# A change to a kernel

A Trainium2 kernel in raw Bass. Each change is traced through the code before it is run; then its result is given, and at the end why.

## The inputs

From the reference program:

~~~python
D_MODEL = 1024
BATCH = 1
SEQ = 256
DEPTH = 1
GRID_W = 64
CTX_LEN = 256
N_HEADS = 8
N_KV_HEADS = 2
HEAD_DIM = 128
ROPE_THETA = 10000.0
Q_BLOCK = 128
CONV_DIM = 512
CONV_WIDTH = 31
FFN_DIM = 2816
FFN_CONV_WIDTH = 3
EPS = 1e-6
Q_DIM = N_HEADS * HEAD_DIM
KV_DIM = N_KV_HEADS * HEAD_DIM
IN_DIM = Q_DIM + 2 * KV_DIM + 2 * CONV_DIM + 2 * D_MODEL
SPLITS = (Q_DIM, Q_DIM + KV_DIM, Q_DIM + 2 * KV_DIM, Q_DIM + 2 * KV_DIM + 2 * CONV_DIM)
CHUNK = 64
HEAD_DIM_2 = 64
H_SB = 8
H_CH = 8
W_SB = H_SB * HEAD_DIM_2
W_CH = H_CH * HEAD_DIM_2
MIX_WIDTH = W_SB + W_CH
LOOKBACK = 8
BAND = (LOOKBACK + 1) * CHUNK
REL_CLIP = 128
D_FF = 2816
PLE_DIM = 256
NEG_INF = -1e30
_drawn_inputs = setup_inputs
def setup_inputs(seed=0):
    out = dict(first_inputs(seed))
    for name, value in second_inputs(seed + 1).items():
        if name != "x":
            out[name + "_2"] = value
    return out
def setup_inputs(seed=0):
    import zlib
    import numpy as np
    out = dict(_drawn_inputs(seed))
    spreads = {}
    factors = {'ctx': 3.254,
     'norm1_g': 8.0,
     'q_norm_g': 8.0,
     'k_norm_g': 8.0,
     'conv_dw_b': 6.132,
     'conv_ln_g': 23.648,
     'conv_ln_b': 23.872,
     'norm2_g': 6.739,
     'ffn_dw_b': 8.0,
     'rel_bias_2': 7.431,
     'g_ffn2_pre_2': 2.803,
     'g_ffn2_post_2': 4.09,
     'g_ple_post_2': 3.073}
    for name, (base, spread) in spreads.items():
        noise = np.random.default_rng([zlib.crc32(name.encode()), seed]).standard_normal(out[name].shape)
        drawn = base * np.exp(spread * noise) if base else spread * noise
        out[name] = __import__('jax').numpy.asarray(drawn.astype(out[name].dtype))
    for name, factor in factors.items():
        out[name] = (out[name] * factor).astype(out[name].dtype)
    return out
~~~

## The kernel

This version passes the check below. Parts that the changes do not touch are left out, as marked.

~~~python
from contextlib import ExitStack
import numpy as np
import concourse.bass as bass
from concourse import mybir
P = 128
D = 1024
KD = D // P
T = 256
TT = T // P
HD = 128
NH = 8
NKV = 2
# ... lines 13 to 17 left out
KF = F // P
# ... lines 19 to 23 left out
CH = 2048
NR = 4
# ... lines 26 to 37 left out
for _name, _rows in VROWS:
# ... lines 39 to 48 left out
for _h in range(NH):
# ... lines 50 to 53 left out
    if _h == 6:
        STAGES.append(("ln_bc", 0, 1))
    _turn = []
    for _ in range(MOD_PER_HEAD[_h]):
        _block, _k = MOD_BLOCKS[1 + len(MOD_AT) // KD], len(MOD_AT) % KD
        MOD_AT.append((_h, _block, _k))
        _turn.append((f"{_block}.{_k}", 1, int(_k == KD - 1)))
    _big = (f"g{_h + 1}", 1, 1) if _h + 1 < NH else ("convout0", 1, 2)
    STAGES += [_big] + _turn if _h == 4 else _turn + [_big]
    if _h == 5:
        STAGES.append(("ln_var", 0, 1))
# ... lines 65 to 68 left out
STAGES += [("wout", 4, 4), ("up0", 22, 22), ("down0", 11, 4), ("up1", 22, 22), ("down1", 11, 4)]
STAGES += [("qa", 2, 2), ("ka", 2, 2), ("va", 2, 2), ("qb", 2, 2), ("stick0", 0, 1), ("kb", 2, 2),
           ("vb", 2, 2), ("stick1", 0, 1), ("band0", 0, 1), ("band1", 0, 1), ("wout2", 4, 4),
           ("up2", 22, 22), ("proj", 1, 0), ("down2", 11, 4), ("gate", 4, 4)]
STREAM = [(_name, _j) for _name, _nc, _ in STAGES for _j in range(_nc)]
_ahead = ["g1", "g2"] + [f"g{_h}" for _h in range(3, NH)] + ["convout0", "convout1", "attnout0"]
_at = STREAM.index(("g0", 0)) + 1
STREAM = [_c for _c in STREAM if _c[0] not in _ahead and not _c[0].startswith("mod")]
_heads = [(_name, 0) for _name in _ahead[:2]]
# ... lines 78 to 80 left out
POS = {_chunk: _c for _c, _chunk in enumerate(STREAM)}
SPLIT, ACC, BANK = {}, {}, []
_s = _free = 0
for _name, _nc, _na in STAGES:
    SPLIT[_name], ACC[_name] = _s, len(BANK)
# ... lines 86 to 92 stand in the diff
    for _ in range(_na):
        BANK.append(_free)
        _free = (_free + 1) % _banks
N_SPLIT = _s
MOD_DONE = {_block: max(_h for _h, _b, _ in MOD_AT if _b == _block) for _block in MOD_BLOCKS[1:]}
MOD_N = {"modB": KD + 1, "modC": KD + 2}
# ... lines 99 to 109 stand in the diff
        _per = _nc // _runs
        if _name == "proj":
            _u += 1
            USED.append(("chunk_used", _u))
        elif _name in TOKEN_STAGES:
            if _j % _per == _per - 1:
                USED.append(("acc_ready", ACC[_name] + _na // _runs * (_j // _per + 1)))
            else:
                _u += 1
                USED.append(("chunk_used", _u))
        else:
            USED.append(("acc_ready", ACC[_name] + _na // _nc * (_j + 1)))
# ... lines 122 to 126 left out
for _name in MOD_BLOCKS[1:]:
    FREED[MOD_ACC[_name]] = ("mod_out", MOD_N[_name])
_freed("q", "q_norm", 1)
_freed("kv", "q_norm", 5)
# ... lines 131 to 148 left out
for _n, _name in enumerate(("down1", "wout2", "down2")):
    _freed(_name, "f_y", 4 * _n + 1)
for _n, _name in enumerate(("qa", "ka", "qb", "kb")):
# ... lines 152 to 158 left out
for _name in ("wout", "down0", "down1", "wout2", "down2", "gate"):
# ... lines 160 to 167 left out
SOURCE = {"q": [wide("w_in", 2 * r) for r in range(4)],
          "kv": [deep("w_in", 4 * r, NH * HD) for r in range(2)],
          "u": [square("w_in", U0 + CD * h + 256 * j) for j in range(2) for h in range(2)],
          "wout": [wide("w_out", 2 * r) for r in range(4)],
          "qa": [square("w_in_2", 256 * j) for j in range(2)],
          "ka": [square("w_in_2", W2 + 256 * j) for j in range(2)],
          "va": [deep("w_in_2", 4 * r, 2 * W2) for r in range(2)],
          "qb": [square("w_in_2", 3 * W2 + 256 * j) for j in range(2)],
          "kb": [square("w_in_2", 4 * W2 + 256 * j) for j in range(2)],
          "vb": [deep("w_in_2", 4 * r, 5 * W2) for r in range(2)],
          "wout2": [wide("w_out_2", 2 * r) for r in range(4)],
          "proj": [wide("w_ple_proj_2", 0)],
          "gate": [wide("w_ple_gate_2", 2 * r) for r in range(4)]}
# ... lines 181 to 184 left out
for _b, _name in enumerate(MOD_BLOCKS[1:]):
    for _k in range(KD):
        SOURCE[f"{_name}.{_k}"] = [("w_mod", _k, 1, (_b + 1) * MB * MW, MB * MW)]
for _j in range(4):
    SOURCE[f"attnout{_j}"] = [square("w_attn_out", 256 * _j)]
for _n, (_gate, _up) in enumerate(((("w_up", 0), ("w_up", F)), (("w_ffn1_gate_2", 0), ("w_ffn1_up_2", 0)),
                                   (("w_ffn2_gate_2", 0), ("w_ffn2_up_2", 0)))):
    SOURCE[f"up{_n}"] = [square(w, c0 + 256 * _j) for _j in range(NPAIR) for w, c0 in (_gate, _up)]
# ... lines 193 to 199 stand in the diff
sc_ready nm_ready p_exp p_rec p_scaled pt_ps pt_done a_hi a_lo g_raw g_sig yb_done ya_done mg_full mg_hi mg_lo
diag g1b_done g2b_ps g2b_done res_y res1 res2 cv_act cv_dve glu_act h_full h_hi h_lo
fin_ss fin_ri fin_x f_ss f_ri f_y f_x fgain
qk2 v2 z_ps z_abs z_exp z_ln sp_raw sp_ready arg_ready a_raw a_ready stick_o
b_ps b_z b_exp b_tps b_t band_o mx_ss mx_ri mx_scaled
p_ps pt_hi pt_lo pw_done gate_s e_y out_y out_x dve_chain pool_chain out_done""".split()
def build(nc, a):
    ctx = ExitStack()
    with ctx:
        def sb(name, shape, dt=F32, where=ctx):
            return where.enter_context(nc.sbuf_tensor(name, shape, dt))
        raw = [sb(f"raw{i}", [P, CH]) for i in range(NR)]
        whi = [sb(f"whi{i}", [P, CH], F32R) for i in range(NR)]
        wlo = [sb(f"wlo{i}", [P, CH], F32R) for i in range(NR)]
        X = sb("X", [P, TT, D])
        XN = sb("XN", [P, TT, D])
        FULL = sb("FULL", [P, KD, T])
        xhi = sb("x_hi", [P, KD, T], F32R)
        xlo = sb("x_lo", [P, KD, T], F32R)
        consts = sb("consts", [P, C_END])
        vt = sb("vt", [P, 3, P])
        sct = sb("sct", [P, KD, 32])
        modv = sb("modv", [P, 16, 2])
        mod2 = sb("mod2", [P, 32])
        gainA = sb("gainA", [P, 3, KD])
# ... lines 225 to 263 left out
        acc = ctx.enter_context(nc.psum_tensor("acc", [P, NR, 512], F32))
# ... lines 265 to 267 left out
        landed = [ctx.enter_context(nc.semaphore(f"landed{i}")) for i in range(NR)]
# ... lines 269 to 278 left out
        def accb(i):
            return acc[:, BANK[i], :]
# ... lines 281 to 283 left out
        full2 = FULL[:, :, :].rearrange("p a b -> p (a b)")
        xn2 = XN[:, :, :].rearrange("p a b -> p (a b)")
        stream = a["stream"]
        kind = []
        mods = 0
        for name, j in STREAM:
# ... lines 290 to 295 stand in the diff
            else:
                kind.append(("lo_done", SPLIT[name] + j + 1))
        conv = XN[:, 1, :].rearrange("p (k n) -> p k n", k=KC)
        block = ctx.enter_context(nc.Block())
        @block.sync
        def _(sp):
            def slot_free(c):
                if c >= NR:
                    sem, value = kind[c - NR]
                    sp.wait_ge(s[sem], value)
            def ring(c):
                slot_free(c)
                sp.dma_start(raw[c % NR][:, :], stream[c, :, :]).then_inc(landed[c % NR], 16)
            def first_block(k):
                if k >= 4:
                    sp.wait_ge(s["moda_ps"], k - 3)
# ... lines 312 to 316 left out
            ring(POS["q", 0])
            first_block(1)
            first_block(2)
            ring(POS["q", 1])
            first_block(3)
            first_block(4)
            ring(POS["q", 2])
            first_block(5)
            first_block(6)
            ring(POS["q", 3])
# ... lines 327 to 331 left out
            for name, j in STREAM[POS["u", 2]:]:
# ... lines 333 to 338 left out
                def pair_load(j, q):
                    sp.dma_start(raw[(c0 + q) % NR][:, :].rearrange("p (a n) -> p a n", a=1),
                                 stream[bass.ds(c0 + 2 * j + q % 2, 1), :, :].rearrange("a p n -> p a n"))\
                        .then_inc(landed[(c0 + q) % NR], 16)
# ... lines 343 to 345 left out
                with sp.Fori(1, 5) as m:
                    for q in range(4):
                        sp.wait_ge(s["lo_done"], SPLIT[name] + 4 * m + q - NR + 1)
# ... lines 349 to 359 left out
        def _(pool):
# ... lines 361 to 388 left out
            for w, gat, factor in ((0, HD, float(HD) ** -0.5), (2, 0, 1.0)):
# ... lines 390 to 398 left out
                if factor != 1.0:
                    pool.tensor_scalar(rope[:, w:w + 2, :], rope[:, w:w + 2, :], factor, None, ALU.mult)\
                        .then_inc(s["tables"], 1)
# ... lines 402 to 444 left out
            pool.wait_ge(s["acc_ready"], ACC["down1"] + 4)
# ... lines 446 to 471 left out
        def _(pe):
            def chunk_ready(n):
                pe.wait_ge(s["lo_done"], n + 1)
# ... lines 475 to 479 left out
            def product(out, xh, xl, wh, wl, x_stationary, start, stop):
                if x_stationary:
                    pe.matmul(out, xh, wh, start=start, stop=False)
                    pe.matmul(out, xh, wl, start=False, stop=False)
                    return pe.matmul(out, xl, wh, start=False, stop=stop)
                pe.matmul(out, wh, xh, start=start, stop=False)
                pe.matmul(out, wh, xl, start=False, stop=False)
                return pe.matmul(out, wl, xh, start=False, stop=stop)
# ... lines 488 to 497 left out
            def tiles_stage(si, i, xh=xhi, xl=xlo, kt=KD, banks=1, n=None):
                chunk_ready(si)
                for b in range(banks):
                    bank_free(i + b)
                    mm = feature_tiles(si, i + b, xh, xl, kt, b, n)
                    mm.then_inc(s["acc_ready"], 1)
            def token_stage(si0, i0, chunks, kt, nb, stats, total, k_ready=None, x_wait=None):
# ... lines 505 to 508 left out
                def multiply(c, x, order):
                    w = [r[(si0 + c) % NR][:, :].rearrange("p (k n) -> p k n", k=kt) for r in (whi, wlo)]
                    xh, xl, t = stats[x]
                    for k, b in order:
# ... lines 513 to 518 left out
                        if kk == total - 1:
                            mm.then_inc(s["acc_ready"], 1)
# ... lines 521 to 526 left out
                for c in range(chunks - 2):
# ... lines 528 to 530 left out
                    mm.then_inc(s["chunk_used"], 1)
                ready(chunks - 2)
                for x in range(len(stats)):
                    tile_ready(x)
                    mm = multiply(chunks - 2, x, by_row)
                    if x == len(stats) - 1:
                        mm.then_inc(s["chunk_used"], 1)
# ... lines 538 to 540 left out
            def mod_chunk(block, k, c):
                i = MOD_ACC[block]
                pe.wait_ge(landed[c % NR], 16 * (c // NR + 1))
# ... lines 544 to 548 left out
                mm.then_inc(s["mod_used" if k < KD - 1 else "acc_ready"], 1)
# ... lines 550 to 563 left out
            def x_ready(n, b):
                pe.wait_ge(s["xlo"], 4 * (n - 1) + b + 1)
            x_tiles = [(xhi, xlo, 0), (xhi, xlo, 1)]
            def first_mod(k):
# ... lines 568 to 575 left out
                mm.then_inc(s["moda_ps"], 1)
# ... lines 577 to 583 left out
            def x_transposes(t):
                pe.wait_ge(s["xn_ready"], t + 1)
                for k in range(KD):
                    mm = pe.transpose(acc[:, k // 2, (k % 2) * T + t * P:(k % 2) * T + (t + 1) * P],
                                      XN[:, t, k * P:(k + 1) * P], ident)
# ... lines 589 to 608 stand in the diff
            first_mod(0)
            x_transposes(1)
            first_turn(0)
            first_mod(1)
            first_turn(1)
            for k in range(2, KD - 1):
# ... lines 615 to 617 left out
            first_mod(KD - 1)
            first_turn(KD - 1)
# ... lines 620 to 622 left out
            def rope_transposes(u):
                heads = 4 if u < 4 else 2
                pe.wait_ge(s["q_rot"], u + 1)
                if u >= 4:
                    pe.wait_ge(s["q_t"], u - 3)
                for h in range(heads):
# ... lines 629 to 634 stand in the diff
            pe.wait_ge(s["q_t"], 4)
            transpose_tokens(1, CTX)
            def before_tile(x):
                if x == 2:
                    x_ready(1, 3)
                elif x == 3:
                    rope_transposes(4)
                    rope_transposes(5)
            token_stage(SPLIT["kv"], ACC["kv"], 2, 4, 1, x_tiles + [(side_hi, side_lo, 0), (side_hi, side_lo, 1)], KD,
# ... lines 644 to 655 left out
            def prob_transposes(h):
                for t in range(TT):
# ... lines 658 to 660 left out
                    for k in range(4):
                        mm = pe.transpose(tp[:, 2 + t, k * P:(k + 1) * P], half(FULL, t)[:, k * P:(k + 1) * P], ident)
                    mm.then_inc(s["pt_ps"], 1)
            PT = FULL[:, 4:8, :]
            def values(h):
# ... lines 666 to 673 left out
                mm.then_inc(s["acc_ready"], 1)
            sq = QT[:, 0:4, :]
            def ln_mean():
# ... lines 677 to 681 left out
                mm.then_inc(s["acc_ready"], 1)
            def ln_var():
# ... lines 684 to 690 left out
                mm.then_inc(s["acc_ready"], 1)
            def ln_broadcast():
# ... lines 693 to 698 left out
                mm.then_inc(s["acc_ready"], 1)
# ... lines 700 to 733 left out
            for j in range(4):
                tiles_stage(SPLIT[f"attnout{j}"], ACC[f"attnout{j}"], side_hi, side_lo)
                if j == 1:
                    pe.wait_ge(s["diag"], 1)
                    for b in range(2):
                        bank_free(ACC["g1b"] + b)
                        pe.matmul(accb(ACC["g1b"] + b), negone, half(XN, 2 + b), start=True, stop=True)\
                            .then_inc(s["acc_ready"], 1)
            token_stage(SPLIT["wout"], ACC["wout"], 4, 2, 2, x_tiles, KD,
                        lambda c: pe.wait_ge(s["mg_lo"], c + 1))
            def ffn_up(n):
                si, i = SPLIT[f"up{n}"], ACC[f"up{n}"]
                def chunk(m, q, norm=None):
# ... lines 747 to 759 left out
                    mm.then_inc(s["acc_ready"], 1)
# ... lines 761 to 825 left out
            token_stage(SPLIT["va"], ACC["va"], 2, 4, 1, x_tiles, KD)
# ... lines 827 to 830 left out
            weigh_values(ACC["stick0"], lambda h: sp4[:, h, :], v2t[0], 0).then_inc(s["acc_ready"], 1)
# ... lines 832 to 834 left out
            token_stage(SPLIT["vb"], ACC["vb"], 2, 4, 1, x_tiles, KD)
            pe.wait_ge(s["a_ready"], 2)
            weigh_values(ACC["stick1"], lambda h: sp4[:, h, :], v2t[0], GH).then_inc(s["acc_ready"], 1)
# ... lines 838 to 852 left out
            def band_values(h):
# ... lines 854 to 862 left out
                if h % GH == GH - 1:
                    mm.then_inc(s["acc_ready"], 1)
# ... lines 865 to 881 left out
            token_stage(SPLIT["wout2"], ACC["wout2"], 4, 2, 2, x_tiles, KD, mixer_ready)
# ... lines 883 to 893 left out
            mm.then_inc(s["chunk_used"], 1)
# ... lines 895 to 903 left out
            def gate_products(t, b, c):
# ... lines 905 to 913 left out
                if c == 3:
                    mm.then_inc(s["acc_ready"], 1)
            gate_transposes(0)
            for c in range(4):
# ... lines 918 to 920 left out
                pe.wait_ge(s["xlo"], 4 * 6 + c + 1)
                for b in range(2):
                    gate_products(0, b, c)
            for b in range(2):
                for c in range(4):
                    if b == 0:
                        pe.wait_ge(s["xlo"], 4 * 7 + c + 1)
                    gate_products(1, b, c)
        @block.scalar
        def _(act):
            n_split = [0]
            def split(si_slot, raw_slot, landed_at, used):
                act.wait_ge(landed[raw_slot], landed_at)
                if used is not None:
                    act.wait_ge(s[used[0]], used[1])
                act.copy(whi[si_slot][:, :], raw[raw_slot][:, :]).then_inc(s["hi_done"], 1)
            chunk_of = [c for c, (what, _) in enumerate(kind) if what == "lo_done"]
            def splits_to(n):
                while n_split[0] < min(n, N_SPLIT):
                    si = n_split[0]
                    c = chunk_of[si]
                    split(si % NR, c % NR, 16 * (c // NR + 1), USED[si - NR] if si >= NR else None)
                    n_split[0] += 1
            def bank_ready(i):
                act.wait_ge(s["acc_ready"], i + 1)
            def x_hi(n, gain, shift, dst, banks=range(4)):
                for b in banks:
                    act.wait_ge(s["xt_ps"], 4 * n + b + 1)
                    if gain is None:
                        ins = act.copy(dst[:, 2 * b:2 * b + 2, :], tp[:, b, :].rearrange("p (k n) -> p k n", k=2))
                    else:
                        for k in (2 * b, 2 * b + 1):
                            ins = act.activation(dst[:, k, :], tp[:, b, (k % 2) * T:(k % 2 + 1) * T], ACT.Identity,
                                                 scale=gain[:, k:k + 1], bias=0.0 if shift is None else shift(k))
                    ins.then_inc(s["xhi"], 1)
            act.dma_start(consts[:, 0:C_FIRST], a["consts"][:, 0:C_FIRST]).then_inc(s["const_in"], 16)
            act.wait_ge(s["vec_in"], 16)
            act.wait_ge(s["sct_zero"], 1)
            act.activation(sct[:, :, 0], vec("c", 8), ACT.Silu)
            act.activation(sct[:, :, 1], vec("c_ctx", 8), ACT.Silu).then_inc(s["silu_c"], 1)
            for t in range(TT):
                act.wait_ge(s[f"x_in{t}"], 16)
                act.activation(XN[:, t, :], X[:, t, :], ACT.Square, scale=float(D) ** -0.5,
                               accum_out=ss[:, t:t + 1]).then_inc(s["ss_ready"], 1)
# ... lines 965 to 988 stand in the diff
                    act.activation(junk[:, :, :].rearrange("p a b -> p (a b)"), CTX[:, t, :], ACT.Square, scale=float(D) ** -0.5,
                                   accum_out=ss[:, t:t + 1]).then_inc(s["ss_ready"], 1)
                for t in range(TT):
                    act.wait_ge(s["ri_ready"], TT + t + 1)
                    act.activation(CTX[:, t, :], CTX[:, t, :], ACT.Identity, scale=ri[:, t:t + 1])\
                        .then_inc(s["xn_ready"], 1)
            def unit_squares(u, i, heads, v_tile):
                bank_ready(i)
                if u:
                    act.wait_ge(s["q_ss"], u)
                if v_tile is not None:
                    act.copy(V[:, v_tile, :], accb(i)[:, NKV * HD:2 * NKV * HD]).then_inc(s["v_done"], 1)
# ... lines 1001 to 1003 left out
                for h in range(heads):
                    ins = act.activation(junk[:, h * HD:(h + 1) * HD], accb(i)[:, h * HD:(h + 1) * HD],
                                         ACT.Square, accum_out=qss[:, 4 * u + h:4 * u + h + 1])
                ins.then_inc(s["q_ss"], 1)
            def unit_out(u):
# ... lines 1009 to 1013 left out
                else:
                    t = (u - 4 + 2) % 4
                    dst = KT[:, :, t * P:(t + 1) * P]
                    ps = tp[:, u % 4, 0:NKV * P].rearrange("p (h n) -> p h n", h=NKV)
# ... lines 1018 to 1024 stand in the diff
                if j == 1:
                    splits_to(SPLIT["kv"] + 2)
                bank_ready(ACC["u"] + 2 * j + 1)
                act.activation(half(XN, j), accb(ACC["u"] + 2 * j + 1), ACT.Sigmoid)\
                    .then_inc(s["glu_sig"], 1)
                if j == 0:
                    splits_to(SPLIT["kv"] + 1)
                    context_norm()
            splits_to(SPLIT["g0"] + 1)
            x_hi(1, gainA[:, 1, :], lambda k: modv[:, k, 1:2], side_hi)
            splits_to(SPLIT["g0"] + 2)
            for u in range(4, 7):
                unit_squares(u, ACC["kv"] + u - 4, NKV, (u - 4 + 2) % 4)
            unit_out(4)
            unit_out(5)
            unit_squares(7, ACC["kv"] + 3, NKV, 1)
            unit_out(6)
            unit_out(7)
            def pv_hi(h):
                bank_ready(ACC[f"pv{h}"])
                act.copy(side_hi[:, h, :], accb(ACC[f"pv{h}"])[:, 0:T]).then_inc(s["a_hi"], 1)
            def g_out(h):
                bank_ready(ACC[f"g{h}"])
                act.copy(G[:, 2 * h:2 * h + 2, :], accb(ACC[f"g{h}"]).rearrange("p (q n) -> p q n", q=2))\
                    .then_inc(s["g_raw"], 1)
            PT = FULL[:, 4:8, :]
            for h in range(NH):
                for t in range(TT):
# ... lines 1053 to 1055 left out
                    act.activation(half(FULL, t), tp[:, t, :], ACT.Exp, bias=nmax[:, t:t + 1],
# ... lines 1057 to 1069 left out
                if h == 6:
                    act.wait_ge(s["ln_n"], 1)
                    for k in range(KC):
                        ins = act.activation(QT[:, k, :], conv[:, k, :], ACT.Silu, scale=vec("conv_ln_g", 1, k),
                                             bias=vec("conv_ln_b", 1, k))
                    ins.then_inc(s["ln_y"], 1)
                    act.wait_ge(s["ln_y"], 1)
                    act.copy(cvt_hi[:, :, :], QT[:, 0:4, :]).then_inc(s["ln_hi"], 1)
# ... lines 1078 to 1090 left out
            for j in range(4):
                splits_to(SPLIT["attnout0"] + 4 + j)
                act.wait_ge(s["mg_full"], j + 1)
                act.copy(xhi[:, 2 * j:2 * j + 2, :], FULL[:, 2 * j:2 * j + 2, :]).then_inc(s["mg_hi"], 1)
                if j == 1:
                    act.wait_ge(s["ln_lo"], 1)
                    for b in range(2):
                        bank_ready(ACC["g1b"] + b)
                        act.copy(bc[:, 0, b * 512:(b + 1) * 512], accb(ACC["g1b"] + b)).then_inc(s["g1b_done"], 1)
# ... lines 1100 to 1103 left out
            def ffn_up(n):
# ... lines 1105 to 1109 left out
                def pair(m, q, more):
                    j = 2 * m + q
                    g = i + 2 * q
                    act.wait_ge(s["acc_ready"], g + 4 * m + 1)
                    if n == 0:
                        for o in range(2):
                            w = 2 * j + o
                            act.activation(half(XN, q)[:, o * T:(o + 1) * T], accb(g)[:, o * T:(o + 1) * T],
                                           ACT.Identity, scale=vt[:, 2, bass.ds(KF + w, 1)],
                                           bias=vt[:, 2, bass.ds(3 * KF + w, 1)]).then_inc(s["cv_act"], 1)
# ... lines 1120 to 1123 left out
                    else:
                        act.activation(half(XN, 2 + q), accb(g), ACT.Silu).then_inc(s["glu_act"], 1)
# ... lines 1126 to 1130 left out
                    act.copy(hhi[:, bass.ds(2 * j, 2), :],
                             half(FULL, q).rearrange("p (o n) -> p o n", o=2)).then_inc(s["h_hi"], 1)
# ... lines 1133 to 1139 left out
            for b in range(2):
                act.wait_ge(s["g2b_ps"], b + 1)
                act.copy(bc[:, 1, b * 512:(b + 1) * 512], tp[:, 1 + b, :]).then_inc(s["g2b_done"], 1)
# ... lines 1143 to 1160 left out
            def qk_out(w, name):
                for j in range(2):
                    bank_ready(ACC[name] + j)
                    act.activation(qk2t[w][:, 2 * j:2 * j + 2, :],
                                   accb(ACC[name] + j).rearrange("p (q n) -> p q n", q=2),
                                   ACT.Copy, scale=HD2 ** -0.5 if w % 2 == 0 else 1.0).then_inc(s["qk2"], 1)
            ez = xn2[:, 0:GH * SC].rearrange("p (h n) -> p h n", h=GH)
            sp4 = full2[:, 0:GH * SC].rearrange("p (h n) -> p h n", h=GH)
            def stick_ln(g):
# ... lines 1170 to 1173 left out
                for h in range(GH):
                    act.activation(ez[:, h, :], ez[:, h, :], ACT.Exp, scale=-1.0).then_inc(s["z_exp"], 1)
                act.wait_ge(s["z_exp"], GH * (g + 1))
                for h in range(GH):
                    act.activation(ez[:, h, :], ez[:, h, :], ACT.Ln, bias=1.0).then_inc(s["z_ln"], 1)
# ... lines 1179 to 1182 left out
            def v_out(n, name):
                for t in range(TT):
                    bank_ready(ACC[name] + t)
                    act.copy(v2t[n][:, t, :], accb(ACC[name] + t)).then_inc(s["v2"], 1)
# ... lines 1187 to 1189 left out
            act.copy(phi[:, :, :], tp[:, 0, :].rearrange("p (k n) -> p k n", k=2)).then_inc(s["pt_hi"], 1)
# ... lines 1191 to 1207 left out
            def band_exp(h):
# ... lines 1209 to 1211 left out
                for t, (lo, hi) in enumerate(((0, P), (P, SC))):
                    ins = act.activation(bpt[:, h % 2, lo:hi], bz[:, h % 2, lo:hi], ACT.Exp,
                                         bias=bmax[:, 2 * h + t:2 * h + t + 1],
# ... lines 1215 to 1217 left out
            for h in range(H2):
# ... lines 1219 to 1221 left out
                act.copy(bt[:, h % 2, :], tp[:, 2 + h % 2, 0:SC]).then_inc(s["b_t"], 1)
# ... lines 1223 to 1232 left out
            def gate_hi(t):
                for b in range(4):
                    act.wait_ge(s["xt_ps"], 4 * (7 + t) + b + 1)
                    act.copy(xhi[:, 2 * b:2 * b + 2, t * P:(t + 1) * P],
                             tp[:, b, :].rearrange("p (k n) -> p k n", k=2)[:, :, t * P:(t + 1) * P])\
                        .then_inc(s["xhi"], 1)
# ... lines 1239 to 1241 left out
            for t in range(TT):
                for j in (2 * t, 2 * t + 1):
                    i = ACC["gate"] + j
                    bank_ready(i)
                    act.activation(half(XN, j), accb(i), ACT.Sigmoid).then_inc(s["gate_s"], 1)
                    act.wait_ge(s["e_y"], j + 1)
                    act.activation(MX[:, t, (j % 2) * 512:(j % 2 + 1) * 512], half(XN, j), ACT.Square,
                                   scale=float(D) ** -0.5, accum_out=fss2[:, j:j + 1]).then_inc(s["f_ss"], 1)
        @block.vector
        def _(dve):
            n_split, n_chain, n_shift = [0], [0], [0]
# ... lines 1253 to 1261 left out
            def splits_to(n):
                while n_split[0] < min(n, N_SPLIT):
                    si = n_split[0]
                    split(si % NR, chunk_of[si] % NR, si + 1)
                    n_split[0] += 1
            def bank_ready(i):
                dve.wait_ge(s["acc_ready"], i + 1)
# ... lines 1269 to 1279 left out
            def x_lo(n, gain, shift, dh, dl, banks=range(4)):
                for b in banks:
                    dve.wait_ge(s["xhi"], 4 * (n - 1) + b + 1)
                    if gain is None:
                        dve.tensor_tensor(dl[:, 2 * b:2 * b + 2, :], tp[:, b, :].rearrange("p (k n) -> p k n", k=2),
                                          dh[:, 2 * b:2 * b + 2, :], ALU.subtract).then_inc(s["xlo"], 1)
                        continue
                    dst = dl if shift is None else FULL
                    for k in (2 * b, 2 * b + 1):
                        ins = dve.scalar_tensor_tensor(dst[:, k, :], tp[:, b, (k % 2) * T:(k % 2 + 1) * T],
                                                       gain[:, k:k + 1], dh[:, k, :], ALU.mult, ALU.subtract)
                    if shift is not None:
                        ins.then_inc(s["shift_dve"], 1)
                        dve.wait_ge(s["shift_dve"], n_shift[0] + 1)
                        n_shift[0] += 1
                        for k in (2 * b, 2 * b + 1):
                            ins = dve.tensor_scalar(dl[:, k, :], FULL[:, k, :], shift(k), None, ALU.add)
                    ins.then_inc(s["xlo"], 1)
            dve.memset(sct[:, :, :], 0.0).then_inc(s["sct_zero"], 1)
            def mod_row(block):
                bank_ready(MOD_ACC[block])
                dve.tensor_copy(modrow[:, :], accb(MOD_ACC[block])).then_inc(s["mod_row"], 1)
            def mod_out(block):
# ... lines 1303 to 1305 left out
                bias = vec("b_mod", 16, 16 * n)
                dve.tensor_tensor(mod2[:, 16 * (n - 1):16 * n].rearrange("p (b q) -> p b q", b=MB),
                                  bias.rearrange("p (b q) -> p b q", b=MB), ps[:, :, :, 0], ALU.add)\
                    .then_inc(s["mod_out"], 1)
            def first_row(k):
                dve.wait_ge(s["moda_ps"], k + 1)
                dve.tensor_copy(modrow[:, (k % 2) * T:(k % 2 + 1) * T], tp[:, k % 2, 0:T]).then_inc(s["mod_row"], 1)
            def first_out(k):
                dve.wait_ge(s["mod_ps"], k + 1)
                by_part = modv[:, :, :].rearrange("p (q k) c -> p q k c", q=2)
                bias = vec("b_mod", 16).rearrange("p (q k c) -> p q k c", q=2, c=1)
                dve.tensor_tensor(by_part[:, :, k, :], bias[:, :, k, :].broadcast_to([P, 2, 2]),
                                  tp[:, 2, 4 * k:4 * k + 4].rearrange("p (q c) -> p q c", q=2), ALU.add)\
                    .then_inc(s["mod_out"], 1)
                dve.wait_ge(s["mod_out"], k + 1)
# ... lines 1321 to 1334 stand in the diff
                dve.tensor_copy(half(FULL, b), acc[:, b, :]).then_inc(s["xt_in"], 1)
            dve.wait_ge(s["vec_in"], 16)
# ... lines 1337 to 1368 stand in the diff
                def by_head(v):
                    return v.rearrange("p (h d) -> p h d", h=heads)
                def table(r):
                    return rope[:, r:r + 1, t * HD:(t + 1) * HD].broadcast_to([P, heads, HD])
# ... lines 1373 to 1378 left out
                dve.tensor_tensor(by_head(qn), by_head(accb(i)[:, 0:w]), r, ALU.mult).then_inc(s["q_norm"], 1)
# ... lines 1380 to 1382 left out
                if kind_ is None:
                    g_ = rope[:, 4:5, 0:HD].broadcast_to([P, heads, HD])
                    dve.tensor_tensor(by_head(t1), by_head(qn), g_, ALU.mult).then_inc(s["q_rot"], 1)
                    return
                dve.tensor_tensor(by_head(t1), by_head(qn), table(kind_), ALU.mult)
                for h in range(heads):
                    ins = dve.tensor_tensor(
                        t2[:, h * HD:(h + 1) * HD].rearrange("p (i two) -> p i two", two=2),
                        qn[:, h * HD:(h + 1) * HD].rearrange("p (i two) -> p i two", two=2)[:, :, ::-1],
                        rope[:, kind_ + 1, t * HD:(t + 1) * HD].rearrange("p (i two) -> p i two", two=2), ALU.mult)
# ... lines 1393 to 1401 stand in the diff
                    pair, i, k = n // (2 * TAPS), n % (2 * TAPS) // 2, n % 2
                    k += 2 * pair
                    at = conv[:, k, :]
                    w = vt[:, 1, KC * i + k:KC * i + k + 1]
                    if i == 0:
                        dve.wait_ge(s["conv_in"], pair + 1)
                        dve.tensor_scalar(at, conv_x[:, k, 0:T], w, vec("conv_dw_b", 1, k), ALU.mult, ALU.add)\
                            .then_inc(s["conv_dve"], 1)
                    else:
                        dve.wait_ge(s["conv_dve"], n - 1)
                        dve.scalar_tensor_tensor(at, conv_x[:, k, i:i + T], w, at, ALU.mult, ALU.add)\
                            .then_inc(s["conv_dve"], 1)
                n_tap[0] = min(n_tap[0] + count, TAPS * KC)
            for j in range(2):
                dve.wait_ge(s["glu_sig"], j + 1)
                dve.tensor_tensor(conv_x[:, 2 * j:2 * j + 2, PAD:PAD + T],
                                  accb(ACC["u"] + 2 * j).rearrange("p (q n) -> p q n", q=2),
                                  half(XN, j).rearrange("p (q n) -> p q n", q=2), ALU.mult)\
                    .then_inc(s["conv_in"], 1)
                splits_to(SPLIT["kv"] + j + 1)
# ... lines 1422 to 1424 left out
            x_lo(1, gainA[:, 1, :], lambda k: modv[:, k, 1:2], side_hi, side_lo)
            splits_to(SPLIT["g0"] + 2)
            for u in range(4, 8):
                unit(u, ACC["kv"] + u - 4, NKV, u % 2, 2 if u < 6 else None)
                conv_taps((2, 7, 8, 12)[u - 4])
            def pv_lo(h):
                i = ACC[f"pv{h}"]
                dve.wait_ge(s["a_hi"], h + 1)
                dve.tensor_tensor(side_lo[:, h, :], acc[:, BANK[i], 0:T], side_hi[:, h, :], ALU.subtract)\
# ... lines 1434 to 1441 left out
            for h in range(NH):
# ... lines 1443 to 1469 left out
                if h == 5:
                    bank_ready(ACC["ln_var"])
                    dve.tensor_copy(lnv, accb(ACC["ln_var"])[:, 0:TT]).then_inc(s["ln_ve"], 1)
# ... lines 1473 to 1481 left out
            def branch_b(j):
# ... lines 1483 to 1486 left out
                dve.tensor_tensor(v, accb(i).rearrange("p (q n) -> p q n", q=2), v, ALU.mult).then_inc(s["yb_done"], 1)
# ... lines 1488 to 1493 left out
            dve.wait_ge(s["mod_out"], MOD_N["modC"])
# ... lines 1495 to 1498 left out
            for j in range(4):
# ... lines 1500 to 1503 left out
                dve.tensor_tensor(v, accb(i).rearrange("p (q n) -> p q n", q=2), v, ALU.mult).then_inc(s["ya_done"], 1)
# ... lines 1505 to 1510 left out
                dve.tensor_tensor(xlo[:, 2 * j:2 * j + 2, :], FULL[:, 2 * j:2 * j + 2, :], xhi[:, 2 * j:2 * j + 2, :],
                                  ALU.subtract).then_inc(s["mg_lo"], 1)
            dve.wait_ge(s["mod_out"], MOD_N["modC"])
            chain(dve.scalar_tensor_tensor(gainA[:, 2, :], mod2[:, 16:24], 1.0, vec("norm2_g", 8), ALU.add, ALU.mult))
            splits_to(SPLIT["wout"] + 4)
            def residual(name, t, gate, first, sem):
                for b in range(2):
                    i = ACC[name] + 2 * t + b
                    bank_ready(i)
                    dve.tensor_tensor(XN[:, t, b * 512:(b + 1) * 512], accb(i), bc[:, gate, b * 512:(b + 1) * 512],
                                      ALU.mult).then_inc(s["res_y"], 1)
                dve.wait_ge(s["res_y"], first + 2 * t + 2)
                dve.tensor_tensor(X[:, t, :], X[:, t, :], XN[:, t, :], ALU.add).then_inc(s[sem], 1)
# ... lines 1524 to 1530 left out
            def ffn_up(n):
# ... lines 1532 to 1536 left out
                def pair(m, q, more):
# ... lines 1538 to 1554 left out
                    dve.wait_ge(s["acc_ready"], u + 4 * m + 1)
                    dve.tensor_tensor(half(FULL, q), accb(u), half(XN, 2 + q), ALU.mult).then_inc(s["h_full"], 1)
# ... lines 1557 to 1559 left out
                    dve.tensor_tensor(hlo[:, bass.ds(2 * j, 2), :], half(FULL, q).rearrange("p (o n) -> p o n", o=2),
                                      hhi[:, bass.ds(2 * j, 2), :], ALU.subtract).then_inc(s["h_lo"], 1)
# ... lines 1562 to 1659 left out
            def group_scale(i, sem):
                for t in range(TT):
                    dve.wait_ge(s["mx_ri"], 2 * i + t + 1)
                    at = MX[:, t, i * W2:(i + 1) * W2]
                    dve.tensor_scalar(at, at, mri[:, 2 * i + t:2 * i + t + 1], None, ALU.mult).then_inc(s[sem], 1)
# ... lines 1665 to 1693 left out
            dve.wait_ge(s["chunk_used"], USED[SPLIT["proj"]][1])
            dve.wait_ge(s["h_lo"], 3 * NPAIR)
            for q in range(4):
                dve.tensor_copy(half(FULL, q), tp[:, q, :]).then_inc(s["pw_done"], 1)
            splits_to(SPLIT["gate"] + 2)
            def gate_lo(t):
                for b in range(4):
                    dve.wait_ge(s["xhi"], 4 * (6 + t) + b + 1)
                    at = slice(t * P, (t + 1) * P)
                    dve.tensor_tensor(xlo[:, 2 * b:2 * b + 2, at],
                                      tp[:, b, :].rearrange("p (k n) -> p k n", k=2)[:, :, at],
                                      xhi[:, 2 * b:2 * b + 2, at], ALU.subtract).then_inc(s["xlo"], 1)
# ... lines 1706 to 1712 left out
            for j in range(2 * TT):
                t, at = j // 2, slice(j % 2 * 512, (j % 2 + 1) * 512)
                dve.wait_ge(s["gate_s"], j + 1)
                dve.tensor_tensor(half(XN, j), half(XN, j), half(FULL, j), ALU.mult).then_inc(s["e_y"], 1)
                dve.wait_ge(s["e_y"], j + 1)
                dve.tensor_tensor(half(FULL, j), half(XN, j), bc[:, 1, at], ALU.mult).then_inc(s["out_y"], 1)
# ... lines 1719 to 1721 left out
                for b in range(2):
                    at = slice(b * 512, (b + 1) * 512)
                    dve.wait_ge(s["out_y"], 2 * t + b + 1)
                    dve.scalar_tensor_tensor(X[:, t, at], half(FULL, 2 * t + b), fri[:, t:t + 1], X[:, t, at],
                                             ALU.mult, ALU.add).then_inc(s["out_x"], 1)
# ... lines 1727 to 1793 left out
~~~

## The check

Each version is built for the chip and then run in the instruction-level simulator with its race detector on. The run must end, and the outputs must be finite and agree with the reference within bounds. A version can fail by a data race, a semaphore race, a deadlock, NaN or inf, wrong values, a read of memory that it has not written, or a refusal by the build. The simulator fills memory that was never written with NaN and refuses most reads of bytes that still belong to an earlier tile.

## Change 1, to the kernel above

~~~diff
--- before.py
+++ after.py
@@ -86,7 +86,8 @@
     if _name.startswith("mod"):
         BANK += [MOD_BANK] * _na
         continue
-    _s += _nc
+    if _name != "q":
+        _s += _nc
     if _name == "g0" or _name == "attnout0":
         _free = 0
     _banks = 3 if _name in ROTATE3 else NR
@@ -99,11 +100,11 @@
 MOD_ACC = {"modB": ACC[f"modB.{KD - 1}"], "modC": ACC[f"modC.{KD - 1}"]}
 def before_in_bank(i):
     return next((n for n in range(i - 1, -1, -1) if BANK[n] == BANK[i]), None)
-TOKEN_STAGES = ("q", "kv", "wout", "down0", "down1", "va", "vb", "wout2", "down2", "gate")
+TOKEN_STAGES = ("kv", "wout", "down0", "down1", "va", "vb", "wout2", "down2", "gate")
 USED = []
 _u = 0
 for _name, _nc, _na in STAGES:
-    if _name.startswith("mod"):
+    if _name.startswith("mod") or _name == "q":
         continue
     _runs = 1
     for _j in range(_nc):
@@ -193,7 +194,7 @@
 for _n, _name in enumerate(("w_down", "w_ffn1_down_2", "w_ffn2_down_2")):
     SOURCE[f"down{_n}"] = [wide(_name, 2 * r) for r in range(11)]
 SEMS = """hi_done lo_done mod_used mod_row mod_ps chunk_used acc_ready const_in rest_in vec_in x_in0 x_in1 ctx_in p_in gain_in table_in
-sct_zero silu_c moda_ps xt_in x0_hi x0_lo mod_out affine1 tables
+sct_zero silu_c moda_ps xt_in x0 q_used x0_hi x0_lo mod_out affine1 tables
 ss_ready ri_ready xn_ready xt_ps shift_dve xhi xlo
 q_ss v_done q_ri q_norm q_rot q_tps q_t
 glu_sig conv_in conv_dve ln_c ln_sq ln_ve ln_r ln_diag ln_n ln_y ln_hi ln_lo
@@ -290,6 +291,8 @@
             block, _, k = name.partition(".")
             if block in MOD_BLOCKS and int(k) == KD - 1:
                 kind.append(("acc_ready", MOD_ACC[block] + 1))
+            elif name == "q":
+                kind.append(("q_used", j + 1) if j < 3 else ("acc_ready", ACC["q"] + 4))
             elif block in MOD_BLOCKS:
                 mods += 1
                 kind.append(("mod_used", mods))
@@ -589,20 +592,17 @@
                     if t == TT - 1 and k % 2:
                         mm.then_inc(s["xt_ps"], 1)
             def q_tile(k):
-                chunk_ready(SPLIT["q"] + k // 2)
-                pe.wait_ge(s["x0_lo"], k + 1)
-                if k == 0:
-                    pe.wait_ge(s["xt_in"], 4)
-                w = [r[(SPLIT["q"] + k // 2) % NR][:, :].rearrange("p (k n) -> p k n", k=2) for r in (whi, wlo)]
+                pe.wait_ge(landed[POS["q", k // 2] % NR], 16 * (POS["q", k // 2] // NR + 1))
+                pe.wait_ge(s["x0"], k + 1)
+                w = raw[POS["q", k // 2] % NR][:, :].rearrange("p (k n) -> p k n", k=2)
                 for b in range(2):
                     for t in range(TT):
-                        mm = product(accb(ACC["q"] + 2 * b + t), xhi[:, k, t * P:(t + 1) * P],
-                                     xlo[:, k, t * P:(t + 1) * P], w[0][:, k % 2, b * 512:(b + 1) * 512],
-                                     w[1][:, k % 2, b * 512:(b + 1) * 512], True, k == 0, k == KD - 1)
+                        mm = pe.matmul(accb(ACC["q"] + 2 * b + t), FULL[:, k, t * P:(t + 1) * P],
+                                       w[:, k % 2, b * 512:(b + 1) * 512], start=(k == 0), stop=(k == KD - 1))
                         if k == KD - 1:
                             mm.then_inc(s["acc_ready"], 1)
                 if k % 2 and k < KD - 1:
-                    mm.then_inc(s["chunk_used"], 1)
+                    mm.then_inc(s["q_used"], 1)
             pe.wait_ge(s["const_in"], 16)
             pe.wait_ge(s["silu_c"], 1)
             x_transposes(0)
@@ -629,6 +629,7 @@
                     mm = pe.transpose(tp[:, u % 4, h * P:(h + 1) * P], half(FULL, 2 * (u % 2))[:, h * P:(h + 1) * P], ident)
                 mm.then_inc(s["q_tps"], 1)
             pe.wait_ge(s["rest_in"], 16)
+            pe.wait_ge(s["x0_lo"], 4)
             for j in range(4):
                 tiles_stage(SPLIT["u"] + j, ACC["u"] + j)
                 rope_transposes(j)
@@ -965,24 +966,21 @@
             for t in range(TT):
                 act.wait_ge(s["ri_ready"], t + 1)
                 act.activation(XN[:, t, :], X[:, t, :], ACT.Identity, scale=ri[:, t:t + 1]).then_inc(s["xn_ready"], 1)
-            def first_hi(k):
+            def first_x(k):
                 act.wait_ge(s["affine1"], k + 1)
-                act.activation(xhi[:, k, :], FULL[:, k, :], ACT.Identity, scale=gainA[:, 0, k:k + 1],
-                               bias=modv[:, k, 0:1]).then_inc(s["x0_hi"], 1)
+                act.activation(FULL[:, k, :], FULL[:, k, :], ACT.Identity, scale=gainA[:, 0, k:k + 1],
+                               bias=modv[:, k, 0:1]).then_inc(s["x0"], 1)
+            def first_hi(b):
+                act.wait_ge(s["x0"], 2 * b + 2)
+                act.copy(xhi[:, 2 * b:2 * b + 2, :], FULL[:, 2 * b:2 * b + 2, :]).then_inc(s["x0_hi"], 1)
             act.wait_ge(s["xt_in"], 4)
-            first_hi(0)
-            splits_to(1)
-            first_hi(1)
-            first_hi(2)
-            splits_to(2)
-            first_hi(3)
-            first_hi(4)
-            splits_to(3)
-            first_hi(5)
-            first_hi(6)
-            splits_to(4)
-            first_hi(7)
-            splits_to(SPLIT["u"] + 1)
+            for k in range(KD):
+                first_x(k)
+                if k == 5:
+                    splits_to(SPLIT["u"] + 1)
+                if k % 2:
+                    first_hi(k // 2)
+            splits_to(SPLIT["u"] + 2)
             def context_norm():
                 act.wait_ge(s["ctx_in"], 16)
                 for t, junk in enumerate((cvt_hi, cvt_lo)):
@@ -1018,7 +1016,7 @@
                 act.copy(dst, ps).then_inc(s["q_t"], 1)
             for u in range(4):
                 unit_squares(u, ACC["q"] + u, 4, None)
-                splits_to(SPLIT["u"] + min(u + 2, 4))
+                splits_to(SPLIT["u"] + min(u + 3, 4))
             for j in range(2):
                 unit_out(2 * j)
                 unit_out(2 * j + 1)
@@ -1321,14 +1319,10 @@
                 dve.scalar_tensor_tensor(gainA[:, 0:2, k], modv[:, 8 + k, :], 1.0,
                                          vec("norm1_g", 1, k).broadcast_to([P, 2]), ALU.add, ALU.mult)\
                     .then_inc(s["affine1"], 1)
-            def first_lo(k):
-                dve.wait_ge(s["x0_hi"], k + 1)
-                dve.wait_ge(s["affine1"], k + 1)
-                dve.scalar_tensor_tensor(FULL[:, k, :], FULL[:, k, :], gainA[:, 0, k:k + 1], xhi[:, k, :], ALU.mult,
-                                         ALU.subtract).then_inc(s["shift_dve"], 1)
-                n_shift[0] += 1
-                dve.wait_ge(s["shift_dve"], n_shift[0])
-                dve.tensor_scalar(xlo[:, k, :], FULL[:, k, :], modv[:, k, 0:1], None, ALU.add).then_inc(s["x0_lo"], 1)
+            def first_lo(b):
+                dve.wait_ge(s["x0_hi"], b + 1)
+                dve.tensor_tensor(xlo[:, 2 * b:2 * b + 2, :], FULL[:, 2 * b:2 * b + 2, :], xhi[:, 2 * b:2 * b + 2, :],
+                                  ALU.subtract).then_inc(s["x0_lo"], 1)
             first_row(0)
             for b in range(4):
                 dve.wait_ge(s["xt_ps"], b + 1)
@@ -1337,32 +1331,25 @@
             dve.wait_ge(s["xt_in"], 4)
             first_out(0)
             first_row(1)
-            first_lo(0)
             first_out(1)
-            splits_to(1)
-            first_lo(1)
             first_row(2)
             first_out(2)
             first_row(3)
-            first_lo(2)
-            splits_to(2)
+            first_lo(0)
             first_out(3)
             first_row(4)
-            first_lo(3)
             first_out(4)
             first_row(5)
-            first_lo(4)
-            splits_to(3)
+            first_lo(1)
             first_out(5)
             first_row(6)
-            first_lo(5)
             first_out(6)
-            splits_to(4)
             first_row(7)
-            first_lo(6)
             first_out(7)
-            first_lo(7)
             splits_to(SPLIT["u"] + 1)
+            first_lo(2)
+            first_lo(3)
+            splits_to(SPLIT["u"] + 2)
             def unit(u, i, heads, t, kind_):
                 w = heads * HD
                 qn, t1, t2 = (half(FULL, x)[:, 0:w] for x in (1, 2 * (u % 2), 3))
@@ -1393,9 +1380,10 @@
                 chain(ins)
                 dve.tensor_tensor(t1, t1, t2, ALU.add).then_inc(s["q_rot"], 1)
             dve.wait_ge(s["tables"], 1)
+            bank_ready(ACC["q"] + 3)
             for u in range(4):
                 unit(u, ACC["q"] + u, 4, u % 2, 0)
-                splits_to(SPLIT["u"] + min(u + 2, 4))
+                splits_to(SPLIT["u"] + min(u + 3, 4))
             n_tap = [0]
             def conv_taps(count):
                 for n in range(n_tap[0], min(n_tap[0] + count, TAPS * KC)):
~~~

### Trace

1. Hunks in order.
 - Tables: `_s` no longer counts "q". `TOKEN_STAGES` and the `USED` loop drop "q". Bank allocation is untouched.
 - `SEMS`: adds `x0` and `q_used`.
 - `kind`: q chunks release their raw slot on `q_used` 1, 2, 3 and then `acc_ready` ACC["q"]+4.
 - PE `q_tile`: one fp32 matmul from `FULL` and `raw`, waiting on `landed` and `x0`, incrementing `q_used`. A wait `x0_lo` 4 comes before the u tiles.
 - ACT: `first_x(k)` applies the affine in place on `FULL`; `first_hi(b)` copies pairs to `xhi`; split calls move.
 - DVE: `first_lo(b)` is a single subtract into `xlo`; the order of first_row/first_out/first_lo/splits changes; `bank_ready(ACC["q"] + 3)` is added before the units; split calls are one chunk ahead.

2. Split numbering. q had four chunks and NR = 4, so every later SPLIT falls by exactly 4 and `si % NR` is unchanged. Do `chunk_of` and `USED` fall with it? `chunk_of` keeps only `"lo_done"` kinds, which now excludes q. `USED` skips q with `continue`. The code splits and consumes u directly after q, so u0..u3 become si 0..3 and kv becomes 4, 5. For si = 4 the guard is USED[0] = ("acc_ready", ACC["u"]+1), the same guard the old si = 8 had through USED[4]. In the middle of the stream, `sp.wait_ge(s["lo_done"], SPLIT[name] + 4 * m + q - NR + 1)` moves with SPLIT. At the end, the `proj` wait reads `USED[SPLIT["proj"]][1]`, whose `_u` no longer counts three q increments. PE no longer makes those three, as q now increments `q_used`. The counts agree.

3. Banks. The loop over `_na` still runs for q, so ACC and BANK do not move and `_freed("q", "q_norm", 1)` keeps its meaning. `acc_ready` still receives four increments at k = 7, one per (b, t).

4. Raw slots. The fixed prologue has q0..q3 in slots 0..3. For q0, `q_tile(0)` and `q_tile(1)` wait `landed[0]` ≥ 16. Can chunk 4 overwrite slot 0, or raise `landed[0]`, too early? `slot_free(4)` waits `q_used` ≥ 1, attached to the last matmul of k = 1. The Trainium skill's TensorE page says matmuls complete in program order, so all eight matmuls on that chunk have finished reading. Middle: k = 3 and k = 5 give 2 and 3 for slots 1 and 2. Last: k = 7 raises no `q_used`, and slot 3 waits ACC["q"]+4 on `acc_ready`, the fourth increment of k = 7. ACT now first waits on `landed[0]` at 32, for u0. No increment can meet two waits in the wrong order.

5. Is the new matmul legal? Both operands are fp32 in SBUF: stationary [P, 128] and moving [P, 512], output one bank of 512 fp32. The `g1b` product is likewise fp32 over `half(XN, ...)` of 512 columns. `start=(k == 0)` is issued once per bank, and the four (b, t) groups lie in four distinct banks, so no `first_mm` clears another group's bits. The unit index u = 2b + t is unchanged. Precision rises, since no lo·lo term is dropped.

6. Was the removed `xt_in` wait needed? q writes acc banks from which DVE copies the transposes. PE now waits `x0` ≥ 1. ACT raises `x0` only after `act.wait_ge(s["xt_in"], 4)`. The last copy out of acc therefore precedes the first q matmul through ACT.

7. `first_x` in place. It reads `FULL[:, k]`, written by DVE under `xt_in`, and `gainA`/`modv`, under `affine1` ≥ k+1, which DVE issues after `dve.wait_ge(s["mod_out"], k + 1)`. `first_hi(b)` waits `x0` ≥ 2b+2 before reading the same engine's result: b = 0 after k = 1, b = 3 after k = 7 with `x0` = 8. DVE `first_lo(b)` waits `x0_hi` ≥ b+1, so `FULL` and `xhi` are both complete. Its result is x − hi, as wanted.

8. Overwriting `FULL`. DVE `unit(0)` writes halves 0, 1 and 3. PE reads all eight k slices until the end of q. Could `unit(0)` write while group 2b+t = 3 of k = 7 is still reading? `bank_ready(ACC["q"] + 3)` waits for the last of the four increments, so PE is finished. ACT's `first_hi` reads are covered by the `x0_hi` ≥ 4 wait in `first_lo(3)`. `first_lo`'s own reads are covered by DVE's waits on its own later increments: `first_lo(1)`'s read of half 1 by the `mod_out` wait in first_out(7), and the reads of halves 0 and 3 by `unit(0)`'s `q_norm` wait before it writes `t1` and `t2`. This closes.

9. `xhi`/`xlo` readers. q no longer waits for lo. The u tiles now get `pe.wait_ge(s["x0_lo"], 4)`, the full count of the new `first_lo` calls, which brings `x0_hi` with it. The kv token stage comes later on PE.

10. `shift_dve`. The old `first_lo` raised it eight times and `n_shift` with it. Both are gone, and `x_lo` waits `n_shift[0] + 1` from 0. Consistent in the printed code.

11. Deadlock walk. ACT runs first_x 0..5, needing `affine1` up to 6. DVE reaches first_out(5) after `first_lo(1)`, which needs `x0_hi` = 2, hence `affine1` = 4, already given by first_out(3). `first_lo(0)` likewise needs only `affine1` 2. ACT then splits u0: `landed[0]` ≥ 32 needs `q_used` 1, from `q_tile(1)` with `x0` ≥ 2, available. `x0` 7 and 8 follow, and `q_tile(6)`, `q_tile(7)` are not needed for u0. DVE `splits_to(u+1)` waits `hi_done` 1, which ACT gives after first_x(5) without needing anything later from DVE. Split u1 needs `q_used` 2, from k = 3. In the unit loops u = 0 splits u2, needing `q_used` 3, and u = 1 splits u3, needing all of q; both are reached without a unit in between on PE. The exact interleaving of `q_tile` in lines 615 to 617 and the SP order in 327 to 331 are left out. The visible dependencies show no cycle.

12. PSUM scratch `tp`. DVE keeps first_row(k+1) after first_out(k) for every k, so the `mod_row` chain still orders the bank 2 read before the next turn. Moving `first_lo` does not touch `tp`. `first_lo` sits after first_row(3) and first_row(5) and touches only SBUF.

13. Unwritten reads. `whi`/`wlo` slots 0..3 are first written by the u splits, and PE waits `lo_done` SPLIT["u"]+j+1 = 1..4 before using them. si < NR needs no `used`, because q never touches those slots now. Semaphores rise by two; the printed names with `landed` come to roughly 130, below the 256 on the core, of which some are reserved.

14. Weighing. The riskiest new access is PE reading `FULL` while DVE's rope units reuse it, closed by `bank_ready(ACC["q"] + 3)`. The next is raw slot reuse, closed by `q_used`. No fault was found; the residual risk is an absolute count on `x0_hi`, `x0_lo` or a slot order in the left-out lines. The forecast is a pass.

Verdict before the run: it passes the check (chance of passing: 84 in 100).

### Result

The version passed the check. It also gave the right result on a Trainium2 chip.

## Why change 1 passed

A near version failed with a data race:

~~~text
RaceCondition: Single-core race (core 0)
WRITE(FULL) without proper synchronization with prior op READ(FULL) which is PE instruction #127, but this WRITE is only synchronized with PE instructions through #125.
Prior Instruction I-821 :  PE Matmult out=[dt.float32@acc_set+1024:[[2048, 128], [1, 512]]] in=[dt.float32@raw3_set+1536:[[2048, 128], [1, 512]], dt.float32@FULL_set+1792:[[2048, 128], [1, 128]]] start_tensor_calc=False stop_tensor_calc=True tile_size=(128, 128) tile_position=(0, 0)  update:S[acc_ready]++1
[cut]
~~~

From that version to this one:

~~~diff
--- before.py
+++ after.py
@@ -1381,4 +1381,5 @@
                 dve.tensor_tensor(t1, t1, t2, ALU.add).then_inc(s["q_rot"], 1)
             dve.wait_ge(s["tables"], 1)
+            bank_ready(ACC["q"] + 3)
             for u in range(4):
                 unit(u, ACC["q"] + u, 4, u % 2, 0)
~~~

The easiest place to break is `FULL`. In the old kernel the q matmuls read `xhi` and `xlo`. Now they read `FULL[:, k, t * P:(t + 1) * P]`, and DVE's `unit(0)` reuses `FULL` halves 1, 0 and 3 as `qn`, `t1` and `t2`.

For the first q bank, `unit(0)` needs only the first of the four `acc_ready` increments made at k = 7. The near version stopped there.

Its message names PE #127. `FULL_set+1792` is 7·256, so k = 7, t = 0. `raw3_set+1536` is 1024 + 512, so b = 1. `acc_set+1024` is the third 512-column bank. DVE was ordered only through #125, which fits the b = 0, t = 0 matmul. Half 3 holds columns 1536 to 2047, so the write is likely `t2` of `unit(0)`; the message does not name it.

The one added line, `bank_ready(ACC["q"] + 3)`, waits for the last q matmul. The skill says matmuls complete in program order, so all `FULL` reads by q are then over. The deciding rule comes from code and message: a buffer's new reader must be finished before its next writer, and one bank's completion does not show that.

This version passed in the simulator and on the chip. The near version on a chip: not run.

The trace in hindsight. The forecast was right. Step 8 decided it: it listed halves 0, 1 and 3, asked about the later groups of k = 7, and closed on the line whose absence gave the race. Recounted: eight matmuls per q chunk, SPLIT down by 4, 122 names plus four `landed` semaphores, or 126, against "roughly 130". Step 4's place of u0 in slot 0, step 11's `q_tile` interleaving and SP order, and step 12's turn chain rested partly on left-out lines. The pass settles the doubt about a slot order or absolute count for this build; the message's `raw3_set` agrees with q3 in slot 3.

To carry over. When matmuls are changed to read a buffer that another engine later reuses as scratch, check that the first overwrite waits for the last matmul reading it, not only for the bank it consumes.
